# A change to a kernel

A Trainium2 kernel in Tile. Each change is traced through the code before it is run; then its result is given, and at the end why.

## The inputs

From the reference program:

~~~python
D_MODEL = 4096
BATCH = 1
SEQ = 256
DEPTH = 1
A_KDIM = 128
A_VDIM = 128
A_WIDTH = D_MODEL // 2
A_HEADS = A_WIDTH // A_VDIM
A_KWIDTH = A_HEADS * A_KDIM
CHUNK = 64
B_HEAD_DIM = 128
B_WIDTH = D_MODEL // 2
B_HEADS = B_WIDTH // (2 * B_HEAD_DIM)
B_QK_WIDTH = B_HEADS * 2 * B_HEAD_DIM
Q_BLOCK = 128
NORM_EPS = 1e-6
SUBLN_EPS = 1e-5
NEG_INF = -1e30
kernel_name = "hgrn2_diffattn_gated_hybrid"
_drawn_inputs = setup_inputs
def setup_inputs(seed: int = 0) -> dict:
    key = jax.random.key(seed)
    ks = jax.random.split(key, 16)
    n_in = 2 * A_KWIDTH + 2 * A_WIDTH + 2 * B_QK_WIDTH + 2 * B_WIDTH + 2 * D_MODEL
    f32 = jnp.float32
    return {
        "x": jax.random.normal(ks[0], (BATCH, SEQ, D_MODEL), f32),
        "norm_w": 1.0 + 0.02 * jax.random.normal(ks[1], (DEPTH, D_MODEL), f32),
        "w_in": jax.random.normal(ks[2], (DEPTH, D_MODEL, n_in), f32) * D_MODEL ** -0.5,
        "lower_bound_table": 1.0 + 0.1 * jax.random.normal(ks[3], (DEPTH + 1, A_KWIDTH), f32),
        "hgrn_norm_w": 1.0 + 0.02 * jax.random.normal(ks[4], (DEPTH, A_VDIM), f32),
        "lambda_q1": 0.1 * jax.random.normal(ks[5], (DEPTH, B_HEAD_DIM), f32),
        "lambda_k1": 0.1 * jax.random.normal(ks[6], (DEPTH, B_HEAD_DIM), f32),
        "lambda_q2": 0.1 * jax.random.normal(ks[7], (DEPTH, B_HEAD_DIM), f32),
        "lambda_k2": 0.1 * jax.random.normal(ks[8], (DEPTH, B_HEAD_DIM), f32),
        "subln_w": 1.0 + 0.02 * jax.random.normal(ks[9], (DEPTH, 2 * B_HEAD_DIM), f32),
        "w_branch_a": jax.random.normal(ks[10], (DEPTH, A_WIDTH, D_MODEL), f32) * A_WIDTH ** -0.5,
        "w_branch_b": jax.random.normal(ks[11], (DEPTH, B_WIDTH, D_MODEL), f32) * B_WIDTH ** -0.5,
        "w_out": jax.random.normal(ks[12], (DEPTH, D_MODEL, D_MODEL), f32) * D_MODEL ** -0.5,
        "final_w": 1.0 + 0.02 * jax.random.normal(ks[13], (D_MODEL,), f32),
    }
def setup_inputs(seed=0):
    import zlib
    import numpy as np
    out = dict(_drawn_inputs(seed))
    spreads = {}
    factors = {'norm_w': 3.172,
     'hgrn_norm_w': 8.0,
     'lambda_q1': 2.817,
     'lambda_k2': 8.0,
     'subln_w': 8.0,
     'final_w': 2.882}
    for name, (base, spread) in spreads.items():
        noise = np.random.default_rng([zlib.crc32(name.encode()), seed]).standard_normal(out[name].shape)
        drawn = base * np.exp(spread * noise) if base else spread * noise
        out[name] = __import__('jax').numpy.asarray(drawn.astype(out[name].dtype))
    for name, factor in factors.items():
        out[name] = (out[name] * factor).astype(out[name].dtype)
    return out
~~~

## The kernel

This version passes the check below. Parts that the changes do not touch are left out, as marked.

~~~python
from collections import deque
from contextlib import ExitStack
import concourse.bass as bass
import concourse.tile as tile
from concourse import mybir
from concourse.masks import make_identity
from concourse._compat import with_exitstack
F32 = mybir.dt.float32
F32R = mybir.dt.float32r
AF = mybir.ActivationFunctionType
ALU = mybir.AluOpType
AX = mybir.AxisListType
PSUM = bass.MemoryType.PSUM
DRAM = bass.MemoryType.DRAM
P = 128
D = 4096
S = 256
KT = D // P
CHUNK = 64
NCH = S // CHUNK
# ... lines 21 to 25 left out
NORM_EPS = 1e-6
SUBLN_EPS = 1e-5
NEG = -1e30
LAM_INIT = 0.2
SCALE = 128 ** -0.5
PIECE = 2048
LOAD_AHEAD = 3
# ... lines 33 to 39 stand in the diff
    nc = tc.nc
    act, dve, pool, pe = nc.scalar, nc.vector, nc.gpsimd, nc.tensor
    const = ctx.enter_context(tc.tile_pool(name="const", bufs=1))
    uy = ctx.enter_context(tc.tile_pool(name="uy", bufs=8))
# ... lines 44 to 52 stand in the diff
    warm = const.tile([P, 1], F32, name="warm")
    dve.memset(warm, 0.0)
    act.activation(warm, warm, AF.Copy)
    idle = const.tile([P, 512], mybir.dt.bfloat16, name="idle")
    dve.memset(idle, 0.0)
    ps_idle = acc.tile([P, 512], F32, name="ps_idle", tag="acc")
    for _ in range(10):
        pe.matmul(ps_idle, idle[:, :P], idle, start=True, stop=True)
    nw_sb = const.tile([P, KT], F32, name="nw_sb")
    pool.dma_start(nw_sb, nw)
    ident = const.tile([P, P], F32, name="ident")
    make_identity(nc, ident)
    ones = const.tile([P, P], F32, name="ones")
    pool.memset(ones, 1.0)
    eps_a = const.tile([P, 1], F32, name="eps_a")
    pool.memset(eps_a, NORM_EPS)
    eps_b = const.tile([P, 1], F32, name="eps_b")
    pool.memset(eps_b, SUBLN_EPS)
# ... lines 71 to 81 stand in the diff
                t = wraw.tile([P, PIECE], F32, name="w", tag="w")
                self.raw[i] = t
                self.loaded += 1
                if i > 1:
                    m = HALF if i < HEAD else PIECE
                    for c in range(0, PIECE, m):
# ... lines 88 to 118 stand in the diff
        q.dma_start(t[:, k : k + n], xT[:, 4 * c + k : 4 * c + k + n, :])
    def split_u(c, t, ut, ks=range(4)):
        for k in ks:
            kt = 4 * c + k
            act.activation(ut[:, k, 0, :], t[:, k, :], AF.Copy, scale=nw_sb[:, kt : kt + 1])
            dve.scalar_tensor_tensor(
                ut[:, k, 1, :], t[:, k, :], nw_sb[:, kt : kt + 1], f32(ut[:, k, 0, :]),
                op0=ALU.mult, op1=ALU.subtract,
            )
    rstd = const.tile([P, 2], F32, name="rstd")
    rstd_bc = const.tile([P, S], F32, name="rstd_bc")
    ssq_x = const.tile([P, 2, 4], F32, name="ssq_x")
    def x_square(i, t):
        r, c = i // 4, i % 4
        nc.sync.dma_start(t, x[r * P : (r + 1) * P, c * 1024 : (c + 1) * 1024])
        act.activation(t, t, AF.Square, accum_out=ssq_x[:, r, c : c + 1])
    def x_rstd():
        ms = const.tile([P, 2], F32, name="ms")
        dve.tensor_reduce(ms, ssq_x, axis=AX.X, op=ALU.add)
        act.activation(ms, ms, AF.Sqrt, scale=1.0 / D, bias=eps_a)
        dve.reciprocal(rstd, ms)
        for t in range(2):
            dve.tensor_scalar(rstd_bc[:, t * P : (t + 1) * P], ident, rstd[:, t : t + 1], None, op0=ALU.mult)
    def x_rstd_bc():
        ps = mx.tile([P, 512], F32, name="ps_r", tag="mx")
        pe.matmul(ps[:, :S], ones, rstd_bc, start=True, stop=True)
        act.activation(rstd_bc, ps[:, :S], AF.Copy)
    todo = deque()
    def step():
        if todo:
            f = todo.popleft()
            if f is not None:
                f()
    def mm_stat(ps, wh, wl, ut, k, first, last):
        pe.matmul(ps, wh, ut[:, k].rearrange("p a s -> p (a s)"), start=first, stop=False)
        pe.matmul(ps[:, :S], wl, ut[:, k, 0, :], start=False, stop=last)
    def sum_halves(ps, dst=None):
        t = gp.tile([P, S], F32, name="half", tag="gt")
        act.activation(t, ps[:, S:], AF.Copy)
        dst = t if dst is None else dst
        dve.tensor_tensor(dst, ps[:, :S], t, op=ALU.add)
        return dst
    def scaled(ps, dst):
# ... lines 162 to 177 stand in the diff
    def stat_unit(m, done):
        st = {}
        def fn(n, hi, lo):
            if n == 0:
                st["ps"] = acc.tile([P, 512], F32, name="ps_s", tag="acc")
            for k in range(8):
                kt = 8 * n + k
                mm_stat(st["ps"], hi[:, k * P : (k + 1) * P], lo[:, k * P : (k + 1) * P],
                        u[kt // 4], kt % 4, kt == 0, kt == KT - 1)
            if n == 3:
                done(st["ps"])
        add([w_stat[m, 0], w_stat[m, 1]], fn)
    def kout_unit(b, done, pre=None):
        st = {}
        def fn(n, hi, lo):
            if n == 0:
                st["ps"] = [acc.tile([P, 512], F32, name=f"ps_k{j}", tag="acc") for j in range(4)]
            if pre:
                pre(n)
            for j in range(4):
                for k in range(2):
                    o = k * 512 + j * P
                    kt = 2 * n + k
                    mm_stat(st["ps"][j], hi[:, o : o + P], lo[:, o : o + P], u[kt // 4], kt % 4, kt == 0, kt == KT - 1)
            if n == 15:
                for j in range(4):
                    done(j, st["ps"][j])
        add([w_mov[b, n] for n in range(8)], fn)
    def mov_mm(ps, ut, k, wh, wl, first, last, ts=(0, 1)):
        for t in ts:
            uh = ut[:, k, 0, t * P : (t + 1) * P]
            ul = ut[:, k, 1, t * P : (t + 1) * P]
            pe.matmul(ps[t], uh, wh, start=first, stop=False)
            pe.matmul(ps[t], uh, wl, start=False, stop=False)
            pe.matmul(ps[t], ul, wh, start=False, stop=last)
    def mov_unit(srcs, src_tiles, done, start=None):
        st = {}
        def fn(n, hi, lo):
            if n == 0:
                st["ps"] = [acc.tile([P, 512], F32, name=f"ps_m{t}", tag="acc") for t in range(2)]
                if start:
                    start(st)
            for k in range(2):
                kt = 2 * n + k
                mov_mm(st["ps"], src_tiles[kt // 4], kt % 4, hi[:, k * 512 : (k + 1) * 512],
                       lo[:, k * 512 : (k + 1) * 512], kt == 0, kt == KT - 1)
# ... lines 224 to 261 stand in the diff
    slw_sb = const.tile([P, 2], F32, name="slw_sb")
    nlam = const.tile([P, 1], F32, name="nlam")
    cmask = const.tile([P, S], F32, name="cmask")
    o_dram = [dram.tile([P, 4, S], F32, name=f"o_dram{g}") for g in range(8)]
    g_dram = [[dram.tile([P, 512], F32, name=f"g_dram{b}_{t}") for t in range(2)] for b in range(16)]
    def tables():
        t2 = const.tile([P, 2, A_HEADS], F32, name="t2")
# ... lines 269 to 275 left out
        for r in range(2):
            dve.tensor_tensor(t2[:, r, :], t2[:, r, :], mxt, op=ALU.subtract)
        act.activation(t2, t2, AF.Exp)
        dve.tensor_tensor(mxt, t2[:, 0, :], t2[:, 1, :], op=ALU.add)
        dve.reciprocal(mxt, mxt)
        dve.tensor_tensor(lb, t2[:, 0, :], mxt, op=ALU.mult)
        dve.tensor_scalar(oml, lb, -1.0, 1.0, op0=ALU.mult, op1=ALU.add)
        pr = const.tile([P, 2], F32, name="pr")
        dve.tensor_tensor(pr, lv[:, 0:2], lv[:, 2:4], op=ALU.mult)
        ps = mx.tile([P, 512], F32, name="ps_l", tag="mx")
        pe.matmul(ps[:, 0:2], ones, pr, start=True, stop=True)
        act.activation(pr, ps[:, 0:2], AF.Exp)
        dve.tensor_tensor(nlam, pr[:, 1:2], pr[:, 0:1], op=ALU.subtract)
        dve.tensor_scalar(nlam, nlam, LAM_INIT, None, op0=ALU.subtract)
        dve.tensor_scalar(slw_sb, slw_sb, 1.0 - LAM_INIT, None, op0=ALU.mult)
        pool.memset(cmask, 1.0)
        pool.memset(cmask.rearrange("p (c s) -> p c s", s=CHUNK)[:, :, 0:1], 0.0)
    with tc.tile_pool(name="tmp", bufs=1) as tmp:
        dist = tmp.tile([P, S], F32, name="dist")
        def big(tag):
            return tmp.tile([P, 4, S], F32, name=tag, tag=tag)
# ... lines 297 to 300 left out
        def rows(t):
            return fl(t).rearrange("p (t c) -> p t c", t=2)
        def finish(T, seg, eps, scale, slot):
            n = 1024 // seg
            o, sq, g = T["o"], T["sq"], T["g"]
            def stats():
                ss = tmp.tile([P, n], F32, name="ss", tag="ss", bufs=2)
                dve.tensor_reduce(ss, fl(sq).rearrange("p (n c) -> p n c", c=seg), axis=AX.X, op=ALU.add)
                act.activation(ss, ss, AF.Sqrt, scale=1.0 / seg, bias=eps)
                dve.reciprocal(ss, ss)
                T["ss"] = ss
            def gate():
                sg = big("sg")
                act.activation(fl(sg), fl(g), AF.Sigmoid)
                pool.tensor_tensor(fl(sg), fl(sg), fl(g), op=ALU.mult)
                T["silu"] = sg
            def apply():
                o3 = fl(o).rearrange("p (n c) -> p n c", c=seg)
                dve.tensor_tensor(o3, o3, T["ss"].unsqueeze(2).to_broadcast([P, n, seg]), op=ALU.mult)
                dve.tensor_tensor(fl(o), fl(o), fl(T["silu"]), op=ALU.mult)
            def turn():
                oT = big("oT")
                for tb in range(2):
                    ps = mx.tile([P, 4, P], F32, name="ps_t", tag="mx")
                    for j in range(4):
                        pe.transpose(ps[:, j], rows(o)[:, tb, j * P : (j + 1) * P], ident)
                    c = slice(tb * P, (tb + 1) * P)
                    if len(scale) == 1:
                        act.activation(oT[:, :, c], ps, AF.Copy, scale=scale[0])
                    else:
                        for i in range(2):
                            act.activation(oT[:, i::2, c], ps[:, i::2], AF.Copy, scale=scale[i])
                pool.dma_start(o_dram[slot], oT)
            return [gate, stats, apply, turn]
        def rows_done(T, k, then):
            def d(st):
                t = T[k] = big(k)
                for i in range(2):
                    act.activation(rows(t)[:, i], st["ps"][i], AF.Copy, scale=rstd[:, i : i + 1])
                todo.extend(then)
            return d
        def hgrn_group(g):
# ... lines 343 to 345 left out
            heads = slice(g * HPG, (g + 1) * HPG)
            def chunks(t):
                return t.rearrange("p h (c s) -> p h c s", s=CHUNK)
            def s1a():
                z, sg = T["z"], big("sg")
                act.activation(fl(sg), fl(z), AF.Sigmoid)
                act.activation(fl(z), fl(z), AF.Sigmoid, scale=-1.0)
# ... lines 353 to 397 left out
            def pv(tb):
                def f():
# ... lines 400 to 408 left out
                    pf = ps.rearrange("p h c -> p (h c)")
# ... lines 410 to 434 left out
            if g == 0:
# ... lines 436 to 442 left out
                for k in range(2):
                    load_x(1, xt[1], 2 * k, 2)
                    stream.load_part(1, 1024 * k, 1024)
                load_x(2, xt[2])
                split_u(0, xt.pop(0), u[0])
            for j in range(HPG):
                stat_unit(g * HPG + j, q_done(j))
            mov_unit([w_mov[12 + g, n] for n in range(8)], u, rows_done(T, "g", []))
            mov_unit([w_mov[4 + g, n] for n in range(8)], u, rows_done(T, "v", [pv(0), pv(1), end]))
        def attn_group(g):
            T = {}
            T["q"], T["k"] = big("q"), big("z")
            def soft(hh):
                def f():
                    H = g * BHPG + hh
                    q, k = T["q"], T["k"]
                    bias = tmp.tile([P, S], F32, name="bias", tag="bias")
                    slope = 2.0 ** (-8.0 * (H + 1.0) / B_HEADS)
                    dve.tensor_scalar(bias, dist, -slope, None, op0=ALU.mult)
                    pool.affine_select(bias[:, P:S], bias[:, P:S], pattern=[[-1, P]], base=0,
                                       channel_multiplier=1, compare_op=ALU.is_ge, fill=NEG)
                    e0 = tmp.tile([P, 2, P], F32, name="e0", tag=f"e0{hh}")
                    e1 = tmp.tile([P, 2, S], F32, name="e1", tag=f"e1{hh}")
                    for qb, e in ((0, e0), (1, e1)):
                        n = P * (qb + 1)
                        ps = mx.tile([P, 512], F32, name="ps_s2", tag="mx")
# ... lines 469 to 472 left out
                        bb = bias[:, S - n : S]
                        for i in range(2):
                            dve.scalar_tensor_tensor(e[:, i], p3[:, i], SCALE, bb, op0=ALU.mult, op1=ALU.add)
                        nm = tmp.tile([P, 2], F32, name="nm", tag="nm", bufs=4)
                        sm = tmp.tile([P, 2], F32, name="sm", tag="sm", bufs=4)
                        dve.tensor_reduce(nm, e, axis=AX.X, op=ALU.max, negate=True)
                        for i in range(2):
                            act.activation(e[:, i], e[:, i], AF.Exp, bias=nm[:, i : i + 1], accum_out=sm[:, i : i + 1])
                        dve.reciprocal(sm, sm)
                        dve.tensor_tensor(sm[:, 1:2], sm[:, 1:2], nlam, op=ALU.mult)
                        dve.tensor_scalar(e[:, 1], e[:, 1], sm[:, 1:2], None, op0=ALU.mult)
                        dve.scalar_tensor_tensor(e[:, 0], e[:, 0], sm[:, 0:1], e[:, 1], op0=ALU.mult, op1=ALU.add)
                    T["e", hh] = (e0, e1)
                return f
            def transp(hh):
                def f():
                    e0, e1 = T["e", hh]
                    ps = mx.tile([P, 512], F32, name="ps_at", tag="mx")
                    pe.transpose(ps[:, 0:P], e0[:, 0, :], ident)
                    pe.transpose(ps[:, P:S], e1[:, 0, 0:P], ident)
                    pe.transpose(ps[:, S : S + P], e1[:, 0, P:S], ident)
                    aT = tmp.tile([P, 3 * P], F32, name="aT", tag=f"aT{hh}")
                    act.activation(aT, ps[:, : 3 * P], AF.Copy)
                    T["aT", hh] = aT
                return f
            def pv(hh):
                def f():
                    if hh == 0:
                        T["o"], T["sq"] = big("o"), big("sq")
                    aT, v = T["aT", hh], rows(T["v"])
                    c = slice(hh * 256, (hh + 1) * 256)
                    ps = mx.tile([P, 2, 256], F32, name="ps_pv", tag="mx")
                    pe.matmul(ps[:, 0], aT[:, 0:P], v[:, 0, c], start=True, stop=True)
                    pe.matmul(ps[:, 1], aT[:, P:S], v[:, 0, c], start=True, stop=False)
                    pe.matmul(ps[:, 1], aT[:, S : S + P], v[:, 1, c], start=False, stop=True)
                    act.activation(rows(T["o"])[:, :, c], ps, AF.Copy)
                    act.activation(rows(T["sq"])[:, :, c], ps, AF.Square)
                return f
            def end():
                todo.extend(finish(T, 256, eps_b, [slw_sb[:, 0:1], slw_sb[:, 1:2]], 4 + g))
            def q_done(j):
                return lambda ps: scaled(ps, T["q"][:, j])
            def k_done(j):
                def d(ps):
                    scaled(ps, T["k"][:, j])
                    if j == 3:
                        todo.extend([soft(0), soft(1), transp(0), transp(1)])
# ... lines 520 to 524 left out
            mov_unit([w_mov[16 + g, n] for n in range(8)], u, rows_done(T, "g", []))
            mov_unit([w_mov[8 + g, n] for n in range(8)], u, rows_done(T, "v", [pv(0), pv(1), end]))
        pool.iota(dist, pattern=[[-1, S]], base=P, channel_multiplier=1, allow_small_or_imprecise_dtypes=True)
        XTAG = ("o", "sq", "g", "oT")
        xt = {c: big(XTAG[c]) for c in range(3)}
        todo.extend([None, None, tables, None])
        todo.extend([lambda i=i: x_square(i, big(XTAG[i % 2])) for i in range(8)])
        todo.extend([x_rstd, x_rstd_bc])
        for g in range(A_GROUPS):
            hgrn_group(g)
            run()
# ... lines 536 to 666 stand in the diff
    return w.reshape(k // 2048, 16, P, n // P, P).transpose(3, 0, 2, 1, 4).reshape(n // P, k // 2048, P, PIECE)
def _mov(w):
    k, n = w.shape
    return w.reshape(k // 512, 4, P, n // 512, 512).transpose(3, 0, 2, 1, 4).reshape(n // 512, k // 512, P, PIECE)
def _wide(w):
    k, n = w.shape
    w = w.reshape(k // 256, 2, P, n // 1024, 2, 512).transpose(3, 0, 2, 1, 4, 5).reshape(n // 1024, k // 256, P, 4, 512)
    return w[:, :, :, [1, 0, 2, 3]].reshape(n // 1024, k // 256, P, PIECE)
def kernel(x, norm_w, w_in, lower_bound_table, hgrn_norm_w, lambda_q1, lambda_k1,
           lambda_q2, lambda_k2, subln_w, w_branch_a, w_branch_b, w_out, final_w):
# ... lines 677 to 679 left out
    a = {n: np.asarray(v) for n, v in dict(
        x=x, norm_w=norm_w, w_in=w_in, lbt=lower_bound_table, hnw=hgrn_norm_w, lq1=lambda_q1, lk1=lambda_k1,
        lq2=lambda_q2, lk2=lambda_k2, slw=subln_w, wa=w_branch_a, wb=w_branch_b, wo=w_out, fw=final_w).items()}
    w = a["w_in"][0]
    c = [0, 2048, 4096, 6144, 8192, 10240, 12288, 14336, 16384, 20480, 24576]
    aq, af, ai, ag, bq, bk, bv, bg, ga, gb = (w[:, c[i] : c[i + 1]] for i in range(10))
    ins = {
        "xT": a["x"][0].T.reshape(KT, P, S).transpose(1, 0, 2),
        "x": a["x"][0],
        "nw": a["norm_w"][0].reshape(KT, P).T,
        "w_stat": np.concatenate([_stat(t) for t in (aq, bq, bk)]),
# ... lines 691 to 697 stand in the diff
        "slw": a["slw"].reshape(2, P).T,
        "fw": a["fw"],
    }
    ins = {n: np.ascontiguousarray(v) for n, v in ins.items()}
    nc = bacc.Bacc("TRN2", target_bir_lowering=False, num_devices=1)
    aps = [nc.dram_tensor(f"in_{n}", v.shape, mybir.dt.from_np(v.dtype), kind="ExternalInput").ap() for n, v in ins.items()]
    o = nc.dram_tensor("out_0", _OUT, F32, kind="ExternalOutput").ap()
    with tile.TileContext(nc) as tc:
        trunk_kernel(tc, *aps, o)
    r = run_bass_kernel_spmd(nc, [{f"in_{n}": v for n, v in ins.items()}], core_ids=[0])
    return r.results[0]["out_0"].reshape(1, S, D)
~~~

## The check

Each version is built for the chip and then run in the instruction-level simulator with its race detector on. The run must end, and the outputs must be finite and agree with the reference within bounds. A version can fail by a data race, a semaphore race, a deadlock, NaN or inf, wrong values, a read of memory that it has not written, or a refusal by the build. The simulator fills memory that was never written with NaN and refuses most reads of bytes that still belong to an earlier tile. Tile gives a tile its slot at its first write; tiles of one tag take their slots in the order in which the code first writes them, while other ready work may be reordered; a deadlock over slots is found when the kernel is built.

## Change 1, to the kernel above

~~~diff
--- before.py
+++ after.py
@@ -33,7 +33,6 @@
 HALF = PIECE // 2
 SPLIT_AHEAD = 3
 HEAD = 4
-KEEP = 10
 AHEAD = 100
 @with_exitstack
 def trunk_kernel(ctx, tc, xT, x, nw, w_stat, w_mov, w_gate, w_branch, w_out, lbt, hnw, lamv, slw, fw, out):
@@ -44,9 +43,10 @@
     wraw = ctx.enter_context(tc.tile_pool(name="wraw", bufs=3))
     whi = ctx.enter_context(tc.tile_pool(name="whi", bufs=4))
     wlo = ctx.enter_context(tc.tile_pool(name="wlo", bufs=4))
-    gp = ctx.enter_context(tc.tile_pool(name="gp", bufs=4))
-    acc = ctx.enter_context(tc.tile_pool(name="acc", bufs=4, space=PSUM))
-    mx = ctx.enter_context(tc.tile_pool(name="mx", bufs=4, space=PSUM))
+    gp = ctx.enter_context(tc.tile_pool(name="gp", bufs=6))
+    early = ctx.enter_context(ExitStack())
+    acc = early.enter_context(tc.tile_pool(name="acc", bufs=4, space=PSUM))
+    mx = early.enter_context(tc.tile_pool(name="mx", bufs=4, space=PSUM))
     dram = ctx.enter_context(tc.tile_pool(name="dram", bufs=1, space=DRAM))
     def f32(ap):
         return ap.bitcast(F32)
@@ -71,11 +71,22 @@
     class Stream:
         def __init__(self):
             self.src = []
+            self.kind = []
+            self.chunks = []
+            self.first = []
             self.raw = {}
             self.split = {}
-            self.keep = {}
             self.loaded = 0
             self.done = 0
+            self.ring = [(whi, wlo)]
+            self.at = 0
+            self.ahead = SPLIT_AHEAD
+        def append(self, src, kind):
+            i = len(self.src)
+            self.src.append(src)
+            self.kind.append(kind)
+            self.first.append(len(self.chunks))
+            self.chunks.extend((i, c) for c in range(4 if kind == "S" else 2))
         def load_to(self, n):
             while self.loaded < min(n, len(self.src)):
                 i = self.loaded
@@ -88,31 +99,45 @@
                         self.load_part(i, c, m)
         def load_part(self, i, c, n):
             nc.sync.dma_start(self.raw[i][:, c : c + n], self.src[i][:, c : c + n])
+        def tiles(self):
+            a, b = self.ring[self.at % len(self.ring)]
+            self.at += 1
+            hi = a.tile([P, HALF], F32R, name="hi", tag="hi")
+            lo = b.tile([P, HALF], F32R, name="lo", tag="lo")
+            return hi, lo
+        def sums(self, i):
+            w = self.raw[i]
+            t = self.raw[i, "T"] = self.tp.tile([P, 1536], F32, name="wt", tag="wt")
+            dve.tensor_tensor(w[:, 0:512], w[:, 0:512], w[:, 512:1024], op=ALU.add)
+            dve.tensor_tensor(t[:, 0:512], w[:, 0:512], w[:, 1536:2048], op=ALU.subtract)
+            dve.tensor_tensor(
+                t[:, 512:1536].rearrange("p (a c) -> p a c", a=2), w[:, 512:1536].rearrange("p (a c) -> p a c", a=2),
+                t[:, 0:512].unsqueeze(1).to_broadcast([P, 2, 512]), op=ALU.subtract,
+            )
         def split_to(self, n):
-            while self.done < min(n, 2 * len(self.src)):
-                i = self.done
-                self.load_to(i // 2 + 1)
-                t = self.raw[i // 2]
-                if i % 2:
-                    del self.raw[i // 2]
-                t = t[:, (i % 2) * HALF : (i % 2 + 1) * HALF]
-                if i in self.keep:
-                    hi, lo = self.keep.pop(i)
-                else:
-                    hi = whi.tile([P, HALF], F32R, name="hi", tag="hi")
-                    lo = wlo.tile([P, HALF], F32R, name="lo", tag="lo")
-                m = HALF // 2 if i < HEAD else HALF
+            while self.done < min(n, len(self.chunks)):
+                i, c = self.chunks[self.done]
+                self.load_to(i + 1)
+                hi, lo = self.tiles()
                 with tc.high_priority(AHEAD):
-                    for c in range(0, HALF, m):
-                        act.activation(hi[:, c : c + m], t[:, c : c + m], AF.Copy)
-                        dve.tensor_tensor(lo[:, c : c + m], t[:, c : c + m], f32(hi[:, c : c + m]), op=ALU.subtract)
-                self.split[i] = (hi, lo)
+                    if self.kind[i] == "S" and c == 0:
+                        self.sums(i)
+                    t = self.raw[i] if c < 2 else self.raw[i, "T"]
+                    o = (c % 2) * HALF
+                    w = HALF if c < 3 else 512
+                    m = HALF // 2 if i < HEAD // 2 else w
+                    for k in range(0, w, m):
+                        act.activation(hi[:, k : k + m], t[:, o + k : o + k + m], AF.Copy)
+                        dve.tensor_tensor(lo[:, k : k + m], t[:, o + k : o + k + m], f32(hi[:, k : k + m]), op=ALU.subtract)
+                if c == (3 if self.kind[i] == "S" else 1):
+                    del self.raw[i]
+                    self.raw.pop((i, "T"), None)
+                self.split[self.done] = (hi, lo)
                 self.done += 1
         def take(self, i):
-            self.split_to(2 * i + SPLIT_AHEAD)
-            yield self.split.pop(2 * i)
-            self.split_to(2 * i + 1 + SPLIT_AHEAD)
-            yield self.split.pop(2 * i + 1)
+            for n in range(self.first[i], self.first[i] + (4 if self.kind[i] == "S" else 2)):
+                self.split_to(n + self.ahead)
+                yield self.split.pop(n)
     stream = Stream()
     u = [uy.tile([P, 4, 2, S], F32R, name="u", tag="uy") for _ in range(8)]
     def load_x(c, t, k=0, n=4, q=nc.sync):
@@ -162,16 +187,18 @@
         t = sum_halves(ps)
         dve.tensor_tensor(dst, t, rstd_bc, op=ALU.mult)
     plan = []
-    def add(srcs, fn):
+    def add(srcs, fn, kinds=None, post=None):
         for n, s in enumerate(srcs):
-            stream.src.append(s)
-            plan.append((n, fn))
+            stream.append(s, kinds[n] if kinds else "P")
+            plan.append((n, fn, kinds, post))
     def run():
         for i in range(run.at, len(plan)):
-            n, fn = plan[i]
+            n, fn, kinds, post = plan[i]
             stream.load_to(i + LOAD_AHEAD)
             for r, (hi, lo) in enumerate(stream.take(i)):
-                fn(2 * n + r, hi, lo)
+                fn((n, r) if kinds else 2 * n + r, hi, lo)
+            if post:
+                post(n)
             step()
         run.at = len(plan)
     run.at = 0
@@ -224,38 +251,123 @@
             if n == 15:
                 done(st)
         add(srcs, fn)
-    def wide_unit(srcs, src_tiles, done):
-        st = {}
-        last = 2 * len(srcs) - 1
-        def cols(r, n):
-            c = n if r % 2 else 1 - n
-            return slice(c * 512, (c + 1) * 512)
+    ORDER = (("P1", "p5"), (0, 1), ("P6", "P7"), (2,))
+    def block(t, n):
+        return 2 * t + n
+    def wide_unit(srcs, kinds, pf, sf, bank, final, post=None, tail=1, kt0=0):
+        last = len(srcs) - 1
+        left = {}
+        for kind in kinds:
+            for b in (("P1", "p5", "P6", "P7", 0, 1, 2) if kind == "S" else (0, 0, 1, 1, 2, 2, 3, 3)):
+                left[b] = left.get(b, 0) + 3
+        mixed = "S" in kinds
+        ps, sb, held, todo_b = {}, {}, {}, []
+        def mm(b, uh, ul, wh, wl):
+            if b not in ps:
+                ps[b] = bank(b)
+                first = True
+            else:
+                first = False
+            for a, w in ((uh, wh), (uh, wl), (ul, wh)):
+                left[b] -= 1
+                pe.matmul(ps[b], a, w, start=first, stop=left[b] == 0)
+                first = False
+            if left[b] == 0:
+                todo_b.append(b)
+                with tc.high_priority(AHEAD):
+                    flush()
+        def flush():
+            while True:
+                for b in todo_b:
+                    if b in (0, 1, 2, 3) and mixed and ("c", b) not in sb:
+                        continue
+                    break
+                else:
+                    return
+                todo_b.remove(b)
+                evict(b)
+        def evict(b):
+            if b in (0, 1, 2, 3):
+                final(b // 2, b % 2, ps[b], sb.get(("c", b)))
+                return
+            t = sb[b] = gp.tile([P, 512], F32, name="ut", tag="gt")
+            if b == "P1":
+                act.activation(t, ps[b], AF.Copy)
+                sb["c", 0] = t
+            elif b == "p5":
+                act.activation(t, ps[b], AF.Copy)
+            elif b == "P6":
+                dve.tensor_tensor(t, ps[b], sb["P1"], op=ALU.add)
+            else:
+                dve.tensor_tensor(t, ps[b], sb["P6"], op=ALU.add)
+                sb["c", 2] = t
+                dve.tensor_tensor(sb["P6"], sb["p5"], sb["P6"], op=ALU.subtract)
+                sb["c", 1] = sb["P6"]
+                dve.tensor_tensor(sb["p5"], sb["p5"], t, op=ALU.subtract)
+                sb["c", 3] = sb["p5"]
+        def plain(n, c, hi, lo, blocks):
+            kt = kt0 + 2 * n + c
+            for t, m in blocks:
+                o = 512 * (m if c else 1 - m)
+                uh, ul = (pf[kt // 4][:, kt % 4, a, t * P : (t + 1) * P] for a in range(2))
+                mm(block(t, m), uh, ul, hi[:, o : o + 512], lo[:, o : o + 512])
         def fn(r, hi, lo):
-            if r == 0:
-                st["ps"] = [[acc.tile([P, 512], F32, name="ps_w", tag="acc") for _ in range(2)] for _ in range(2)]
-            ps = st["ps"]
-            if r < last - 1:
-                for n in range(2):
-                    c = cols(r, n)
-                    mov_mm([ps[t][n] for t in range(2)], src_tiles[r // 4], r % 4, hi[:, c], lo[:, c], r == 0, False)
+            n, c = r
+            if kinds[n] == "S":
+                for i, b in enumerate(ORDER[c]):
+                    t = {"P1": (0, 0), 0: (0, 1), 2: (1, 1)}.get(b)
+                    if t:
+                        kt = kt0 + 2 * n + t[1]
+                        uh, ul = (pf[kt // 4][:, kt % 4, a, t[0] * P : (t[0] + 1) * P] for a in range(2))
+                    else:
+                        s = {"p5": 0, "P6": 1, "P7": 2, 1: 3}[b]
+                        uh, ul = (sf[n][:, s, a, :] for a in range(2))
+                    i = {0: 1 - i}.get(c, i)
+                    mm(b, uh, ul, hi[:, i * 512 : (i + 1) * 512], lo[:, i * 512 : (i + 1) * 512])
                 return
-            st[r] = hi, lo
-            if r < last:
+            if n <= last - tail:
+                plain(n, c, hi, lo, [(0, 0), (0, 1), (1, 0), (1, 1)])
                 return
-            for n in range(2):
-                for t in range(2):
-                    for k in (last - 1, last):
-                        hi, lo = st[k]
-                        c = cols(k, n)
-                        mov_mm({t: ps[t][n]}, src_tiles[k // 4], k % 4, hi[:, c], lo[:, c], False, k == last, (t,))
-                    done(t, n, ps[t][n])
-        add(srcs, fn)
-    def gate_unit(q):
-        def done(t, n, ps):
-            g = gp.tile([P, 512], F32, name="gt", tag="gt")
-            act.activation(g, ps, AF.Sigmoid, scale=rstd[:, t : t + 1])
+            held[r] = hi, lo
+            if n < last or c == 0:
+                return
+            for blocks in ([[(t, m)] for t in range(2) for m in range(2)] if tail == 1
+                           else [[(t, m) for m in range(2)] for t in range(2)]):
+                for (k, c2), w in held.items():
+                    plain(k, c2, *w, blocks)
+        add(srcs, fn, kinds, post)
+    PLAIN = ["P"] * 16
+    def mix(n, s):
+        return ["S" if i in s else "P" for i in range(n)]
+    def gate_unit(q, kinds, sf, bank, scale=None, post=None):
+        def final(t, n, ps, g):
+            if g is None:
+                g = gp.tile([P, 512], F32, name="gt", tag="gt")
+                act.activation(g, ps, AF.Sigmoid, scale=rstd[:, t : t + 1] if scale else 1.0)
+            else:
+                dve.tensor_tensor(g, ps, g, op=ALU.add)
+                act.activation(g, g, AF.Sigmoid)
             pool.dma_start(g_dram[2 * q + n][t], g)
-        wide_unit([w_gate[q, n] for n in range(16)], u, done)
+        wide_unit([w_gate[q, n] for n in range(16)], kinds, u, sf, bank, final, post)
+    def s_form(pool_, f):
+        s = gp.tile([P, 4, P], F32, name="s", tag="gt")
+        a11, a21, a12, a22 = (f[:, k, t * P : (t + 1) * P] for k in range(2) for t in range(2))
+        dve.tensor_tensor(s[:, 0], a21, a22, op=ALU.add)
+        dve.tensor_tensor(s[:, 1], s[:, 0], a11, op=ALU.subtract)
+        dve.tensor_tensor(s[:, 2], a21, a11, op=ALU.subtract)
+        dve.tensor_tensor(s[:, 3], a12, s[:, 1], op=ALU.subtract)
+        t = pool_.tile([P, 4, 2, P], F32R, name="sf", tag="sf")
+        act.activation(t[:, :, 0, :], s, AF.Copy)
+        dve.tensor_tensor(t[:, :, 1, :], s, f32(t[:, :, 0, :]), op=ALU.subtract)
+        return t
+    def p_form(ut, k, f):
+        act.activation(ut[:, k : k + 2, 0, :], f, AF.Copy)
+        dve.tensor_tensor(ut[:, k : k + 2, 1, :], f, f32(ut[:, k : k + 2, 0, :]), op=ALU.subtract)
+    def joined(n):
+        f = gp.tile([P, 2, S], F32, name="f", tag="gt")
+        t, k = u[n // 2], 2 * (n % 2)
+        dve.tensor_tensor(f, f32(t[:, k : k + 2, 0, :]), f32(t[:, k : k + 2, 1, :]), op=ALU.add)
+        return f
     lb = const.tile([P, A_HEADS], F32, name="lb")
     oml = const.tile([P, A_HEADS], F32, name="oml")
     hnw_sb = const.tile([P, 1], F32, name="hnw_sb")
@@ -536,131 +648,187 @@
         for g in range(4):
             attn_group(g)
             run()
-        gate_unit(0)
+        def norm(n):
+            f = joined(n)
+            dve.tensor_tensor(f, f, rstd_bc.unsqueeze(1).to_broadcast([P, 2, S]), op=ALU.mult)
+            p_form(u[n // 2], 2 * (n % 2), f)
+        gate_unit(0, PLAIN, None, lambda b: acc.tile([P, 512], F32, name="ps_w", tag="acc"), scale=True, post=norm)
         run()
         while todo:
             step()
-    with tc.tile_pool(name="op", bufs=1) as op:
-        oh = [op.tile([P, 4, 2, S], F32R, name=f"oh{g}") for g in range(8)]
-        def o_load(g, a):
-            t = op.tile([P, 2, S], F32, name="ol", tag="gl", bufs=4)
-            nc.sync.dma_start(t, o_dram[g][:, 2 * a : 2 * a + 2])
-            return t
-        def o_split(g, a, t):
-            c = slice(2 * a, 2 * a + 2)
-            act.activation(oh[g][:, c, 0, :], t, AF.Copy)
-            dve.tensor_tensor(oh[g][:, c, 1, :], t, f32(oh[g][:, c, 0, :]), op=ALU.subtract)
-        ol = {}
-        for g in range(8):
-            for a in range(2):
-                todo.extend([lambda i=(g, a): ol.update({i: o_load(*i)}), None, None, lambda i=(g, a): o_split(*i, ol.pop(i))])
-        for q in range(1, 8):
-            gate_unit(q)
-        y = []
-        def branch_unit(q):
-            rows, g = {}, {}
-            def g_load(br):
-                for n in range(2):
-                    for t in range(2):
-                        gl = g[t, n] = op.tile([P, 512], F32, name="gl", tag="gl", bufs=4)
-                        nc.sync.dma_start(gl, g_dram[8 * br + 2 * q + n][t])
-            def a_done(t, n, ps):
-                r = rows[t, n] = gp.tile([P, 512], F32, name="yr", tag="gt")
-                dve.tensor_tensor(r, ps, g[t, n], op=ALU.mult)
-            def b_done(t, n, ps):
-                r, gl = rows[t, n], g[t, n]
-                dve.tensor_tensor(gl, ps, gl, op=ALU.mult)
-                dve.tensor_tensor(r, r, gl, op=ALU.add)
-                todo.append(lambda: turn(t, n))
-            def turn(t, n):
-                if t == 0:
-                    y.append(uy.tile([P, 4, 2, S], F32R, name="y", tag="uy"))
-                yt = y[2 * q + n]
-                ps = mx.tile([P, 4, P], F32, name="ps_y", tag="mx")
-                for j in range(4):
-                    pe.transpose(ps[:, j], rows[t, n][:, j * P : (j + 1) * P], ident)
-                c = slice(t * P, (t + 1) * P)
-                act.activation(yt[:, :, 0, c], ps, AF.Copy)
-                dve.tensor_tensor(yt[:, :, 1, c], ps, f32(yt[:, :, 0, c]), op=ALU.subtract)
-            todo.extend([lambda: g_load(0)] + [None] * 7 + [lambda: g_load(1)])
-            wide_unit([w_branch[0, q, n] for n in range(8)], oh[:4], a_done)
-            wide_unit([w_branch[1, q, n] for n in range(8)], oh[4:], b_done)
-        for q in range(4):
-            run()
-            branch_unit(q)
-        run()
-    with tc.tile_pool(name="hp", bufs=1) as hp:
-        hbuf = hp.tile([P, 2, D], F32, name="hbuf")
-        ssq = hp.tile([P, 2, 8], F32, name="ssq_h")
-        before = hp.tile([P, 2], F32, name="before")
-        def block_io(b):
-            c = slice(b * 512, (b + 1) * 512)
-            xr = hp.tile([P, 2, 512], F32, name="xr", tag="xr", bufs=2)
-            pool.dma_start(xr, x[:, c].rearrange("(t p) c -> p t c", p=P))
-            fwt = hp.tile([P, 512], F32, name="fwt", tag="fwt", bufs=2)
-            pool.dma_start(fwt, fw[None, c].to_broadcast([P, 512]))
-            return xr, fwt
-        def h_done(b, io, t, ps):
-            xr, fwt = io
-            hs = hbuf[:, t, b * 512 : (b + 1) * 512]
-            dve.tensor_tensor(hs, ps, xr[:, t], op=ALU.add)
-            act.activation(xr[:, t], hs, AF.Square, accum_out=ssq[:, t, b : b + 1])
-            pool.tensor_tensor(hs, hs, fwt, op=ALU.mult)
-        def out_rows(t):
-            r = hp.tile([P, 1], F32, name="r_h", tag="r_h", bufs=2)
-            act.activation(r, ssq[:, t, 7:8], AF.Sqrt, scale=1.0 / D, bias=before[:, t : t + 1])
-            dve.reciprocal(r, r)
-            c = 0
-            for n, on_act in ((512, 0), (512, 1), (1024, 0), (1024, 1), (1024, 0)):
-                hs = hbuf[:, t, c : c + n]
-                if on_act:
-                    act.activation(hs, hs, AF.Copy, scale=r)
-                else:
-                    dve.tensor_scalar(hs, hs, r, None, op0=ALU.mult)
-                nc.sync.dma_start(out[t * P : (t + 1) * P, c : c + n], hs)
-                c += n
-        def out_unit(b):
-            def start(st):
-                st["io"] = block_io(b)
-            def done(st):
+    early.close()
+    psb = ctx.enter_context(tc.tile_pool(name="psb", bufs=1, space=PSUM))
+    whi2 = ctx.enter_context(tc.tile_pool(name="whi2", bufs=3))
+    wlo2 = ctx.enter_context(tc.tile_pool(name="wlo2", bufs=3))
+    stream.tp = ctx.enter_context(tc.tile_pool(name="wt", bufs=1))
+    sp = ctx.enter_context(tc.tile_pool(name="sp", bufs=8))
+    op = ctx.enter_context(tc.tile_pool(name="op", bufs=4))
+    stream.ring = [(whi, wlo)] * 4 + [(whi2, wlo2)] * 3
+    stream.ahead = 5
+    def bank(b, names=(0, 1, 2, 3, "P1", "p5", "P6", "P7")):
+        return psb.tile([P, 512], F32, name="ps_w", tag=f"b{names.index(b)}")
+    def bank2(b):
+        return bank(("P1", "p5", "P6", "P7")[b])
+    SPLIT = (0, 2, 4, 6, 8, 10, 12, 14)
+    us = {}
+    def u_sums(n):
+        if n in SPLIT:
+            us[n] = s_form(sp, joined(n))
+    oh, ol = [], {}
+    def o_load(n):
+        t = ol[n] = gp.tile([P, 2, S], F32, name="ol", tag="gt")
+        nc.sync.dma_start(t, o_dram[n // 2][:, 2 * (n % 2) : 2 * (n % 2) + 2])
+    def o_split(n):
+        if n % 2 == 0:
+            oh.append(uy.tile([P, 4, 2, S], F32R, name="oh", tag="uy"))
+        p_form(oh[n // 2], 2 * (n % 2), ol.pop(n))
+    def o_next(n):
+        if n % 2:
+            o_load(n - 1)
+            o_load(n)
+        if n > 1 and n % 2 == 0:
+            o_split(n - 2)
+            o_split(n - 1)
+    def o_end():
+        o_split(14)
+        o_split(15)
+    gate_unit(1, PLAIN, None, bank, post=u_sums)
+    for q in range(2, 7):
+        gate_unit(q, mix(16, SPLIT), us, bank)
+    gate_unit(7, PLAIN, None, bank, post=o_next)
+    y, ys, yl = [], {}, {}
+    y_dram = [dram.tile([P, 4, S], F32, name=f"y_dram{b}") for b in range(8)]
+    def y_load(n):
+        t = yl[n] = gp.tile([P, 2, S], F32, name="yl", tag="gt")
+        pool.dma_start(t, y_dram[n // 2][:, 2 * (n % 2) : 2 * (n % 2) + 2])
+    def y_split(n):
+        if n % 2 == 0:
+            y.append(uy.tile([P, 4, 2, S], F32R, name="y", tag="uy"))
+        f = yl.pop(n)
+        p_form(y[n // 2], 2 * (n % 2), f)
+        if n in Y_SPLIT:
+            ys[n] = s_form(sp, f)
+    Y_SPLIT = (0, 2, 4, 6, 8, 10, 12)
+    def y_next(n):
+        if n > 0:
+            y_split(n - 1)
+        y_load(n)
+    def branch_unit(q):
+        rows, g = {}, {}
+        def g_load(br):
+            for n in range(2):
                 for t in range(2):
-                    h_done(b, st["io"], t, st["ps"][t])
-            mov_unit([w_out[b, n] for n in range(8)], y, done, start)
-        def last_unit(b):
-            st = {"kept": []}
-            def mms(t, n, hi, lo):
-                for k in range(2):
-                    kt = 2 * n + k
-                    mov_mm(st["ps"], y[kt // 4], kt % 4, hi[:, k * 512 : (k + 1) * 512],
-                           lo[:, k * 512 : (k + 1) * 512], kt == 0, kt == KT - 1, t)
-            def fn(n, hi, lo):
+                    gl = g[t, n] = op.tile([P, 512], F32, name="gl", tag="gl")
+                    nc.sync.dma_start(gl, g_dram[8 * br + 2 * q + n][t])
+        def a_final(t, n, ps, _):
+            gl = g[t, n]
+            dve.tensor_tensor(gl, ps, gl, op=ALU.mult)
+            rows[t, n] = gl
+        def b_final(t, n, ps, _):
+            r, gl = rows[t, n], g[t, n]
+            dve.tensor_tensor(gl, ps, gl, op=ALU.mult)
+            dve.tensor_tensor(r, r, gl, op=ALU.add)
+            todo.append(lambda: turn(t, n))
+        def turn(t, n):
+            ps = psb.tile([P, 4, P], F32, name="ps_y", tag=f"b{2 * t + n}")
+            for j in range(4):
+                pe.transpose(ps[:, j], rows[t, n][:, j * P : (j + 1) * P], ident)
+            yt = gp.tile([P, 4, P], F32, name="yt", tag="gt")
+            act.activation(yt, ps, AF.Copy)
+            pool.dma_start(y_dram[2 * q + n][:, :, t * P : (t + 1) * P], yt)
+        def post(n):
+            if n == 0:
+                g_load(0)
+                if q == 0:
+                    o_end()
+        def post_b(n):
+            if n == 0:
+                g_load(1)
+            if q == 3:
+                y_next(n)
+        wide_unit([w_branch[0, q, n] for n in range(8)], PLAIN[:8], oh, None, bank2, a_final, post)
+        wide_unit([w_branch[1, q, n] for n in range(8)], PLAIN[:8], oh, None, bank, b_final, post_b, kt0=16)
+    for q in range(4):
+        branch_unit(q)
+    hp = ctx.enter_context(tc.tile_pool(name="hp", bufs=1))
+    ssq = hp.tile([P, 2, 8], F32, name="ssq_h")
+    before = hp.tile([P, 2], F32, name="before")
+    h_dram = [dram.tile([P, 2, 2, 512], F32, name=f"h_dram{b}") for b in range(3)]
+    hb = {}
+    last_rows = {}
+    def out_rows(t):
+        r = hp.tile([P, 1], F32, name="r_h", tag="r_h", bufs=2)
+        dve.tensor_reduce(r, ssq[:, t, 6:8], axis=AX.X, op=ALU.add)
+        act.activation(r, r, AF.Sqrt, scale=1.0 / D, bias=before[:, t : t + 1])
+        dve.reciprocal(r, r)
+        parts = [(3072, last_rows[t, 0], 0), (3584, last_rows[t, 1], 1)]
+        parts += [(1024 * q, hb[q][:, t * 1024 : (t + 1) * 1024], q % 2) for q in range(3)]
+        for c, hs, on_act in parts:
+            if on_act:
+                act.activation(hs, hs, AF.Copy, scale=r)
+            else:
+                dve.tensor_scalar(hs, hs, r, None, op0=ALU.mult)
+            nc.sync.dma_start(out[t * P : (t + 1) * P, c : c + hs.shape[1]], hs)
+    def out_unit(q):
+        xr, fwt = {}, {}
+        def io(n):
+            for m in range(2):
+                b = 2 * q + m
+                c = slice(b * 512, (b + 1) * 512)
+                fwt[m] = op.tile([P, 512], F32, name="fwt", tag="gl")
+                pool.dma_start(fwt[m], fw[None, c].to_broadcast([P, 512]))
+        def io_x(t):
+            for m in range(2):
+                b = 2 * q + m
+                xr[t, m] = op.tile([P, 512], F32, name="xr", tag="gl")
+                nc.sync.dma_start(xr[t, m], x[t * P : (t + 1) * P, b * 512 : (b + 1) * 512])
+        def final(t, n, ps, tile_):
+            b = 2 * q + n
+            xt = xr[t, n]
+            if tile_ is None:
+                tile_ = gp.tile([P, 512], F32, name="h", tag="gt")
+                dve.tensor_tensor(tile_, ps, xt, op=ALU.add)
+            else:
+                dve.tensor_tensor(tile_, ps, tile_, op=ALU.add)
+                dve.tensor_tensor(tile_, tile_, xt, op=ALU.add)
+            act.activation(xt, tile_, AF.Square, accum_out=ssq[:, t, b : b + 1])
+            dve.tensor_tensor(tile_, tile_, fwt[n], op=ALU.mult)
+            if q < 3:
+                pool.dma_start(h_dram[q][:, t, n], tile_)
+            else:
+                last_rows[t, n] = tile_
+                if n == 1:
+                    out_rows(t)
+            if t == 0 and n == 1:
+                io_x(1)
+        def post(n):
+            if n == 10:
+                io(n)
+                io_x(0)
+            if q == 0:
                 if n == 0:
-                    st["ps"] = [acc.tile([P, 512], F32, name=f"ps_m{t}", tag="acc") for t in range(2)]
-                    st["io"] = block_io(b)
-                if n == 4:
-                    dve.tensor_reduce(before, ssq[:, :, 0:7], axis=AX.X, op=ALU.add)
+                    y_split(7)
+                if n < 4:
+                    y_load(8 + n)
+                if 0 < n < 5:
+                    y_split(7 + n)
+                if 6 <= n < 10:
+                    y_load(6 + n)
+                if 6 < n < 11:
+                    y_split(5 + n)
+            if q == 3:
+                if n in (2, 4, 6):
+                    i = n // 2 - 1
+                    hb[i] = uy.tile([P, 2048], F32, name="hb", tag="uy")
+                    pool.dma_start(hb[i], h_dram[i].rearrange("p t n c -> p (t n c)"))
+                if n == 9:
+                    dve.tensor_reduce(before, ssq[:, :, 0:6], axis=AX.X, op=ALU.add)
                     dve.tensor_scalar(before, before, 1.0 / D, NORM_EPS, op0=ALU.mult, op1=ALU.add)
-                if n < KEEP:
-                    mms((0, 1), n, hi, lo)
-                    return
-                mms((0,), n, hi, lo)
-                st["kept"].append((n, hi, lo))
-                if n < 15:
-                    return
-                h_done(b, st["io"], 0, st["ps"][0])
-                out_rows(0)
-                for a in st["kept"]:
-                    mms((1,), *a)
-                h_done(b, st["io"], 1, st["ps"][1])
-                out_rows(1)
-            i = 2 * len(stream.src)
-            for n in range(KEEP, 12):
-                stream.keep[i + n] = (hp.tile([P, HALF], F32R, name=f"khi{n}"), hp.tile([P, HALF], F32R, name=f"klo{n}"))
-            add([w_out[b, n] for n in range(8)], fn)
-        for b in range(7):
-            out_unit(b)
-        last_unit(7)
-        run()
+        kinds = PLAIN if q == 0 else mix(16, Y_SPLIT)
+        wide_unit([w_out[q, n] for n in range(16)], kinds, y, ys, bank, final, post, 3 if q == 3 else 1)
+    for q in range(4):
+        out_unit(q)
+    run()
 _OUT = (S, D)
 def _stat(w):
     k, n = w.shape
@@ -691,7 +859,7 @@
         "w_mov": np.concatenate([_mov(t) for t in (af, ai, bv, ag, bg)]),
         "w_gate": np.concatenate([_wide(ga), _wide(gb)]),
         "w_branch": np.stack([_wide(a["wa"][0]), _wide(a["wb"][0])]),
-        "w_out": _mov(a["wo"][0]),
+        "w_out": _wide(a["wo"][0]),
         "lbt": a["lbt"].reshape(2, A_HEADS, P).transpose(2, 0, 1),
         "hnw": a["hnw"].reshape(P, 1),
         "lamv": np.concatenate([a[n] for n in ("lq1", "lq2", "lk1", "lk2")]).T,
~~~

### Trace

1. The diff in order:
   - `KEEP` goes. `gp` grows from 4 to 6 slots. `acc` and `mx` move into `early`.
   - `Stream` gains kinds "P" (2 chunks) and "S" (4 chunks), `sums`, tag `wt`, and a ring over `whi`/`whi2`.
   - `add`/`run` gain `kinds` and `post`.
   - `wide_unit` is rewritten with the products P1, p5, P6, P7 and blocks 0 to 3. `s_form`, `p_form` and `joined` are new.
   - `norm` rescales `u` during gate 0.
   - `early.close()` is followed by `psb` (bufs=1, tags b0..b7), `whi2`, `wlo2`, `wt`, `sp` and `op`.
   - Gates 1 to 7, the branches and the output units are queued, then one `run()` executes them. `oh` and `y` live in tag `uy`, and `y` passes through `y_dram`.
   - `w_out` takes the `_wide` layout.

2. Is the seven-product algebra right? `_wide` puts B12, B11, B21, B22 at columns 0, 512, 1024, 1536.
   - `sums` gives w0 = B11+B12, t0 = w0−B22, t1 = B11−t0 = B22−B12 and t2 = B21−t0.
   - `s_form` unpacks k outer, t inner, which matches a11, a21, a12, a22. Then s0 = A21+A22, s1 = s0−A11, s2 = A21−A11, s3 = A12−s1.
   - With `i = {0: 1 - i}.get(c, i)`, P1 = A11·B11 and p5 = s0·w0. Block 0 takes A12·B21 and block 1 takes s3·B22. P6 = s1·t0, P7 = s2·t1, block 2 = A22·t2.
   - C12: p5−P1−P6 = s1·B22+A11·B12, and adding s3·B22 leaves A12·B22+A11·B12.
   - C21: P1+P6+P7+A22·t2 = A21·B11+A22·B21.
   - C22: p5−(P1+P6+P7) = A21·B12+A22·B22.

   The in-place subtractions in `evict` follow that order. The values are right.

3. Do the `left` counts reach zero? An S source adds 3 for each of seven keys, and `ORDER` visits each once with three matmuls. A P source adds 6 for each block, and its two chunks give 3 each. `mm` starts a bank only on its first write, and each bank holds one group, so no other group's start clears its bits.

4. Is scaling applied exactly once? Gate 0 uses unscaled `u` and `scale=rstd`. `norm(n)` runs after `fn` for source n. Held source 15 is consumed inside `fn` before `post(15)`. Gates 1 to 7 then use scale 1.0. It is applied once.

5. Do the weight slots suffice? With `ahead = 5`, take(n) has chunks n..n+4 live. A held pair gives h..h+5, six in all. The last unit with tail 3 holds six chunks, the final ones. Any seven consecutive ring entries hold four `whi` and three `whi2`, so seven slots cover this. For `wraw`, chunk 2i+5 belongs to source i+2, already loaded, and source i−1 is fully split, so three slots suffice. `wt` is finished by chunk 3 of one S before the next `sums`.

6. SBUF in bytes after `tmp` closes:
   - `uy` 65536, `wraw` 24576, `whi`+`wlo` 32768, `gp` 12288, `whi2`+`wlo2` 24576, `wt` 6144, `sp` 32768, `op` 8192. The sum is 206848.
   - Constants come to about 4900: cmask, rstd_bc and idle 3072, ident and ones 1024, the small ones padded to 32 bytes. Some declarations are left out. `hp` adds about 160.

   The total is near 211900. The Trainium skill (SBUF) puts usable space at about 208 KiB, 212992 bytes. It fits narrowly. The `tmp` phase cannot be summed fully.

7. Does `oh` find slots in `uy`? At gate 7, n=2, `o_split(0)` takes the slot of `u[0]`, last used at n=1. At n=14 `oh[6]` follows `u[6]`, used to n=13. `oh[7]` comes in `o_end`, after gate 7. Each old reader precedes the new writer.

8. Do the PSUM tags work through the branches? Branch A uses `bank2`, b4 to b7. Branch B uses `bank`, b0 to b3. `b_final` queues `turn(t, n)`, whose tile has `tag=f"b{2 * t + n}"`, again b0 to b3. `run` calls `step()` once per source.
   - For q=0, B source 7 runs all four finals and its step emits turn(0,0) on b0. The next three steps follow A(q=1) sources 0, 1, 2, which occupy b4 to b7. Turns on b1, b2, b3 find B's tiles read and finished.
   - The middle trips q=1 and q=2 are the same.

9. What follows B at q=3? The next source is `out_unit(0)` source 0, built with `wide_unit([w_out[q, n] ...], kinds, y, ys, bank, final, post, ...)`. This is `bank`, so b0 to b3, for q=0 as well.
   - B source 7 queues four turns and its step emits only turn(0,0).
   - Out source 0 runs `plain` over (0,0),(0,1),(1,0),(1,1). Each `mm` calls `bank(b)` and starts an accumulation in b0, b1, b2, b3.
   - The step after source 0 emits turn(0,1), whose `ps_y` asks for tag b1. Steps after sources 1 and 2 ask for b2 and b3.

   Could the out tiles be released by then? With 16 P sources `left[b]` starts at 96. It reaches 0 only when source 15 runs its held chunks. `psb` has bufs=1, and the out tile on b1 is first written earlier in the code than turn(0,1)'s, so it owns the slot.

10. Could source 15 complete without those turns? For q=3, turn(0,1) executes `pool.dma_start(y_dram[2 * q + n][:, :, t * P ...])` into `y_dram[7]` columns 0..127. turn(1,0) fills the second half of `y_dram[6]`, and turn(1,1) that of `y_dram[7]`.
    - Output source 6 runs `y_load(12)`, source 8 `y_load(14)`, source 9 `y_load(15)`. `y_split(12)` to `y_split(15)` fill `y[6]` and `y[7]`.
    - Sources 12 to 15 read kt 24 to 31, which are `y[6]` and `y[7]`.

    So turn(0,1) needs b1 free. b1 needs out source 15. Source 15 needs `y[7]`, then `y_dram[7]`, then turn(0,1). The cycle closes. Reordering ready work cannot open it, because slots of one tag are taken in the order of first writes. Tags b2 and b3 form similar cycles.

11. Remaining places: the `op` pool holds two `fwt` and two `xr`, and `io_x(1)` comes after both t=0 finals free `xr`. `last_rows[0, *]` are read by `out_rows(0)` before the t=1 finals. `before` sums blocks 0 to 5 at n=9 of q=3, after their squares. No earlier fault appears.

12. The algebra, the scaling and the weight ring hold. The fault met first, on every schedule, is the PSUM slot cycle between `out_unit(0)` on b1 to b3 and the three pending `turn` tiles on the same single-slot tags. The forecast is a deadlock over slots, found while the kernel is built.

Verdict before the run: it deadlocks (chance of passing: 4 in 100).

### Result

The version deadlocked.

~~~text
DeadlockException: Deadlock detected!
Tile gl_16833 (needed by I-16834, InstDMACopy from kernel.py::722) is waiting for a slot of tag 'gl' (without tag= or offset=, a tile's tag is its name) of pool 'op' (bufs=4); all of that tag's slots are held by gl_16540, gl_16542, gl_16544, gl_16546.
Tile hi_17471 (needed by I-17473, InstActivation from kernel.py::130) is waiting for a slot of tag 'hi' (without tag= or offset=, a tile's tag is its name) of pool 'whi' (bufs=4); all of that tag's slots are held by hi_17337, hi_17353, hi_17371, hi_17375.
Tile w_17555 (needed by I-17556, InstDMACopy from kernel.py::101) is waiting for a slot of tag 'w' (without tag= or offset=, a tile's tag is its name) of pool 'wraw' (bufs=3); all of that tag's slots are held by w_17453, w_17487, w_17521.
Tile hi_17539 (needed by I-17541, InstActivation from kernel.py::130) is waiting for a slot of tag 'hi' (without tag= or offset=, a tile's tag is its name) of pool 'whi2' (bufs=3); all of that tag's slots are held by hi_17409, hi_17429, hi_17455.
If the tiles on a line above must be live at the same time, raise bufs= for their tag or give some of them another tag.
  line 873, in kernel: with tile.TileContext(nc) as tc:
~~~

## Trying a fix

The first message line concerns tag `gl` of pool `op`: four slots, held by gl_16540 to gl_16546, with gl_16833 waiting for a slot, needed by a DMA. Only `g_load` names tiles `gl`. `g_load(0)` fills all four; the new `a_final` multiplies in place and keeps them through `rows[t, n] = gl`. `g_load(1)` then needs four more, yet rows end only in `turn`, after `b_final` has read those new tiles. The `hi` and `w` waits follow behind. Products need other storage. Four more `op` slots cost 8192 bytes, beyond step 6's margin; `gp` has six slots, so the row belongs there. Steps 9 and 10 describe a second cycle, on b1 to b3, absent from this message. `out_unit(0)` needs banks apart from pending turns: `bank2`, free since branch A of q=3.

~~~diff
--- before.py
+++ after.py
@@ -722,7 +722,6 @@
                     nc.sync.dma_start(gl, g_dram[8 * br + 2 * q + n][t])
         def a_final(t, n, ps, _):
-            gl = g[t, n]
-            dve.tensor_tensor(gl, ps, gl, op=ALU.mult)
-            rows[t, n] = gl
+            r = rows[t, n] = gp.tile([P, 512], F32, name="yr", tag="gt")
+            dve.tensor_tensor(r, ps, g[t, n], op=ALU.mult)
         def b_final(t, n, ps, _):
             r, gl = rows[t, n], g[t, n]
@@ -826,5 +825,5 @@
                     dve.tensor_scalar(before, before, 1.0 / D, NORM_EPS, op0=ALU.mult, op1=ALU.add)
         kinds = PLAIN if q == 0 else mix(16, Y_SPLIT)
-        wide_unit([w_out[q, n] for n in range(16)], kinds, y, ys, bank, final, post, 3 if q == 3 else 1)
+        wide_unit([w_out[q, n] for n in range(16)], kinds, y, ys, bank2 if q == 0 else bank, final, post, 3 if q == 3 else 1)
     for q in range(4):
         out_unit(q)
~~~

The A finals now release `gl` before `g_load(1)`, and `out_unit(0)` accumulates in b4 to b7 while turns use b1 to b3. The new risk is tag `gt`: four rows, plus `yl` and `s` during branch B of q=3, make six of six; later four rows, `yl` and `yt` again make six. Each extra tile is released without needing a seventh. SBUF does not grow. A hidden fault in the long rewritten tail remains possible. Chance of passing: 80 in 100.

The patched version passed the check.

The run confirms that the two hunks together build, finish and agree with the reference; it was not made on a chip. Neither hunk was tested alone, so the need for `bank2` rests on the printed lines. The patch cures the slot fault and keeps the seven-product form. It gives up free room in `gp`: in branch B of q=3, a `y_load` can wait for a slot. Emptying `todo` after that branch could have served instead of `bank2`.

## Why change 1 failed

The rule that decides is that a slot is reused only when its tile's last access is over. Before the change `a_done` wrote its product into a `yr` tile of `gp`, so the loaded gate tiles ended with branch A and the next `g_load` found them free. The PSUM cycle has the same rule: a single-slot tag must not be given to a long accumulation while a pending reader's result, on which that accumulation depends, still has to pass through it. No run showed that second cycle by itself.

On a chip. The build stops while the instructions are being ordered, so no program exists and nothing reaches a chip.

The trace in hindsight. The outcome was right by a wrong cause: the trace blamed PSUM tags b1 to b3, the message names `gl` of `op`. The false steps are 11, "No earlier fault appears", and 12, "The fault met first": branch unit 0 already asks for a fifth `gl` tile while its rows hold all 4 slots. Step 11 counted `op` only for the output unit, and step 8 walked the branches for PSUM alone. The cycle of steps 9 and 10 follows from the printed lines, but the reported stop came earlier, so it is not run by itself. The patched version does not have it: `bank2 if q == 0 else bank` puts the first output unit on b4 to b7. Step 6 rested partly on left-out constants; the patched version adds no SBUF and was built, so its space sufficed, though the sum itself is not confirmed.

To carry over. When a change makes a loaded tile carry a result onward in place, count that tag's live tiles up to the last reader, including the next load of the same tag, in every unit that uses the pool.
